# A change to a kernel

A Trainium2 kernel in raw Bass. Each change is traced through the code before it is run; then its result is given, and at the end why.

## The inputs

From the reference program:

~~~python
D_MODEL = 1024
BATCH = 1
SEQ = 512
DEPTH = 2
GRID_W = 64
CTX_LEN = 256
N_MIXERS = 2
HEAD_DIM = 64
N_Q_HEADS = D_MODEL // HEAD_DIM
N_KV_HEADS = N_Q_HEADS // 4
GQA_GROUP = N_Q_HEADS // N_KV_HEADS
Q_DIM = N_Q_HEADS * HEAD_DIM
KV_DIM = N_KV_HEADS * HEAD_DIM
WINDOW = 128
ATTN_BLOCK = 128
ROPE_THETA = 10000.0
ROPE_AXIS_DIM = HEAD_DIM // 2
CONV_WIDTH = 3
D_FF_DENSE = 2816
N_EXPERTS = 8
TOP_K = 2
D_FF_EXPERT = 3584
MOE_BLOCK = 128
LN_EPS = 1e-5
MASK_VALUE = -1e30
DEEPNORM_ALPHA = (2 * DEPTH) ** 0.25
DEEPNORM_BETA = (8 * DEPTH) ** -0.25
N_ATTN_LAYERS = (DEPTH + N_MIXERS - 1) // N_MIXERS
N_CONV_LAYERS = DEPTH // N_MIXERS
N_DENSE_LAYERS = (DEPTH + 1) // 2
N_MOE_LAYERS = DEPTH // 2
kernel_name = 'hybrid_window_gqa_shortconv_moe_dit'
_drawn_inputs = setup_inputs
def setup_inputs(seed: int = 0) -> dict:
    key = jax.random.key(seed)
    ks = jax.random.split(key, 22)
    D = D_MODEL
    def nrm(k, shape, scale):
        return jax.random.normal(k, shape, jnp.float32) * scale
    return {
        'x': nrm(ks[0], (BATCH, SEQ, D), 1.0),
        'c': nrm(ks[1], (BATCH, D), 1.0),
        'ctx': nrm(ks[2], (BATCH, CTX_LEN, D), 1.0),
        'c_ctx': nrm(ks[3], (D,), 1.0),
        'w_mod': nrm(ks[4], (DEPTH, D, 6 * D), 0.5 * D ** -0.5),
        'b_mod': nrm(ks[5], (DEPTH, 6 * D), 0.01),
        'ln_g': 1.0 + nrm(ks[6], (DEPTH, 2, D), 0.02),
        'ln_b': nrm(ks[7], (DEPTH, 2, D), 0.02),
        'attn_w_qkv': nrm(ks[8], (N_ATTN_LAYERS, D, Q_DIM + 2 * KV_DIM), D ** -0.5),
        'attn_w_o': nrm(ks[9], (N_ATTN_LAYERS, Q_DIM, D), Q_DIM ** -0.5 * DEEPNORM_BETA),
        'attn_sink': nrm(ks[10], (N_ATTN_LAYERS, N_Q_HEADS), 0.5),
        'conv_w_in': nrm(ks[11], (N_CONV_LAYERS, D, 3 * D), D ** -0.5),
        'conv_w': nrm(ks[12], (N_CONV_LAYERS, CONV_WIDTH, D), CONV_WIDTH ** -0.5),
        'conv_w_out': nrm(ks[13], (N_CONV_LAYERS, D, D), D ** -0.5 * DEEPNORM_BETA),
        'ffn_w1': nrm(ks[14], (N_DENSE_LAYERS, D, D_FF_DENSE), D ** -0.5),
        'ffn_w3': nrm(ks[15], (N_DENSE_LAYERS, D, D_FF_DENSE), D ** -0.5),
        'ffn_w2': nrm(ks[16], (N_DENSE_LAYERS, D_FF_DENSE, D), D_FF_DENSE ** -0.5 * DEEPNORM_BETA),
        'moe_router': nrm(ks[17], (N_MOE_LAYERS, D, N_EXPERTS), D ** -0.5),
        'moe_w1': nrm(ks[18], (N_MOE_LAYERS, N_EXPERTS, D, D_FF_EXPERT), D ** -0.5),
        'moe_w3': nrm(ks[19], (N_MOE_LAYERS, N_EXPERTS, D, D_FF_EXPERT), D ** -0.5),
        'moe_w2': nrm(ks[20], (N_MOE_LAYERS, N_EXPERTS, D_FF_EXPERT, D), D_FF_EXPERT ** -0.5 * DEEPNORM_BETA),
    }
def setup_inputs(seed=0):
    import zlib
    import numpy as np
    out = dict(_drawn_inputs(seed))
    spreads = {}
    factors = {'ctx': 6.689, 'c_ctx': 3.238, 'b_mod': 6.411, 'attn_sink': 64.0}
    for name, (base, spread) in spreads.items():
        noise = np.random.default_rng([zlib.crc32(name.encode()), seed]).standard_normal(out[name].shape)
        drawn = base * np.exp(spread * noise) if base else spread * noise
        out[name] = __import__('jax').numpy.asarray(drawn.astype(out[name].dtype))
    for name, factor in factors.items():
        out[name] = (out[name] * factor).astype(out[name].dtype)
    return out
~~~

## The kernel

This version passes the check below. Parts that the changes do not touch are left out, as marked.

~~~python
from contextlib import ExitStack, contextmanager
import concourse.bass as bass
from concourse import mybir
F32 = mybir.dt.float32
F32R = mybir.dt.float32r
I32 = mybir.dt.int32
U32 = mybir.dt.uint32
ALU = mybir.AluOpType
ACT = mybir.ActivationFunctionType
AX = mybir.AxisListType
P = 128
D = 1024
KD = D // P
T = 512
CTX = 256
HD = 64
NH = 16
NKV = 4
FF = 2816
NE = 8
FE = 3584
UNIT = 2048
BLK = 128
NBLK = T // BLK
WIN = 3 * BLK
NKEY = CTX + WIN
FF_PARTS = (8, 6, 8)
GROUPS = FE // 512
# ... lines 29 to 34 stand in the diff
SCALE = HD ** -0.5
MASKED = -1e30
DOWN6 = ([0, 1], [2, 3, 4], [5, 6, 7])
NPAIR = NBLK * NH // 2
# ... lines 39 to 50 left out
MOD_A = 8
MOD_E = 12
MOD_B = 4
N_MODB = 7
MOD_AT = {"dn0": 0, "up1": 1, "dn1": 2, "up2": 3, "up2b": 4, "co": 5}
SM = {}
# ... lines 57 to 59 left out
    SM[_n] = (_o, _o + _w)
# ... lines 61 to 63 left out
N_RC = 272
class Turns:
    def __init__(self):
        self.at, self.levels = {}, []
    def n(self, key):
        v = self.at.get(key, 0) + 1
        self.at[key] = v
        for i, per in self.levels:
            if per.get(key):
                v = i * per[key] + v
        return v
    def skip(self, key, k):
        self.at[key] = self.at.get(key, 0) + k
# ... lines 77 to 80 left out
    def loop(self, eng, count, per, start=0):
        before = dict(self.at)
# ... lines 83 to 91 left out
def program(nc, small, xT_in, ctxT_in, rope, maskin, rconst, lnrow, w_mod, w_pre, w_moe, out):
    with ExitStack() as ctx:
        def sem(name):
            return ctx.enter_context(nc.semaphore(name))
        base = 16512
        limit = 229344
        cur = [base]
        def put(name, shape, dt, at=None):
            size = 4
            for s in shape[1:]:
                size *= s
            off = cur[0] if at is None else at
            t = nc.alloc_sbuf_tensor_at(name, shape, dt, offset=off)
            if at is None:
                cur[0] += size
                assert cur[0] <= limit, (name, cur[0])
            else:
# ... lines 109 to 114 stand in the diff
        LO = [put(f"lo{i}", [P, UNIT], F32R) for i in range(3)]
        o_xz = cur[0]
        XZ = put("xz", [P, KD, T], F32)
        o_ah = cur[0]
# ... lines 119 to 125 stand in the diff
        SILC = put("silc", [P, KD, 2], F32)
        IDR = put("idr", [P, P], F32R)
        NRM = put("nrm", [P, NH], F32)
        NM = put("nm", [P, NH], F32)
# ... lines 130 to 134 left out
        cur[0] = (cur[0] + 63) // 64 * 64
        r2 = cur[0]
# ... lines 137 to 174 left out
        XTH = put("xth", [P, KD, CAP], F32R, o_xz)
        XTL = put("xtl", [P, KD, CAP], F32R, o_xz + 8192)
        XR = put("xr", [P, 4, D], F32, r2)
        RAW += [put(f"raw{i}", [P, UNIT], F32, r2 + 16384 + 8192 * (i - 4)) for i in (4, 5)]
        XG = put("xg", [P, 2, D], F32, r2 + 32768)
        HH = put("hh", [P, 2, CAP], F32R, r2 + 40960)
        HL = put("hl", [P, 2, CAP], F32R, r2 + 43008)
        SE = put("se", [P, 2, CAP], F32, r2 + 45056)
        HE = put("he", [P, 2, CAP], F32, r2 + 47104)
# ... lines 184 to 189 left out
        RT = put("rt", [P, N_RC], F32, r2 + 45088)
# ... lines 191 to 207 left out
        OH = put("oh", [P, 2, 4, NE], F32, o + 1504)
        MM = put("mm", [P, 4, NE], F32, o + 1760)
        DD = put("dd", [P, 4, 4], F32, o + 1888)
        PB = put("pb", [P, 4, NE], F32, o + 1952)
        PT1 = put("pt1", [P, 4, NE], F32, o + 2080)
        DF = put("df", [P, 2, 4], F32, o + 2208)
# ... lines 214 to 219 stand in the diff
        GA = put("ga", [P, 2, 4], F32, o + 32)
        RI = put("ri", [P, 16], I32, o + 64)
        assert o + 128 <= limit
        LNR = put("lnr", [P, 2, D], F32, base)
        G2R = put("g2r", [P, D], F32, base + 8192)
        DG = put("dg", [P, KD, P], F32, base + 12288)
        YG = [[put(f"yg{i}{c}", [P, D], F32, base + 16384 + 8192 * i + 4096 * c) for c in range(2)] for i in range(4)]
        ZF = [put(f"zf{i}", [P, D], F32, base + 49152 + 4096 * i) for i in range(4)]
        JUNK = [put(f"junk{i}", [P, D], F32, base + 65536 + 8704 * i) for i in range(2)]
        DGA = put("dga", [P, 8, P], F32, base + 69632)
        ST = put("st", [P, 2, 4], F32, base + 73728)
        STV = put("stv", [P, 4], F32, base + 73760)
        STR = put("str", [P, 4], F32, base + 73792)
# ... lines 233 to 239 stand in the diff
        raw_used = [sem(f"raw_used{i}") for i in range(6)]
        hi_ready = [sem(f"hi_ready{i}") for i in range(6)]
        unit_done = [sem(f"unit_done{i}") for i in range(3)]
        pair_free = [sem(f"pair_free{i}") for i in range(3)]
# ... lines 244 to 261 left out
            "first_half_done", "part_done", "rstd_ready", "shift_ready", "norm_rows", "u_ready", "xn_ready", "t_ready"))
        sg_ready, f_ready, fh_ready, fl_ready = map(sem, ("silu_ready", "f_ready", "fh_ready", "fl_ready"))
        cs_ready, yc_ready = sem("cs_ready"), sem("yc_ready")
        mask_ready, pos_full, gate_in, gate_exp = map(sem, ("choice_ready", "pos_full", "gate_in", "gate_exp"))
# ... lines 266 to 272 stand in the diff
        se_ready, he_ready, hh_ready, hl_ready = map(sem, ("se_ready", "he_ready", "hh_ready", "hl_ready"))
        up_done = [sem("up_first_done"), sem("up_second_done")]
        y_full, ys_a, ys_b, ys_free, y_out = map(sem, ("y_full", "ys_a", "ys_b", "ys_free", "y_out"))
# ... lines 276 to 284 left out
        ident = sm("ident")
        mean_w = sm("mean")
        bmod = sm("bmod").rearrange("p (v t) -> p v t", v=2)
# ... lines 288 to 302 left out
        def ring_per(svs):
            per = {}
            for r in svs:
# ... lines 306 to 312 stand in the diff
                 5: LO5[:].rearrange("p (k n) -> p k n", k=KD)}
        RAW_TURN = {("raw", r): 1 for r in range(6)}
        XT_ORDER = (0, 1, 3, 2)
# ... lines 316 to 354 left out
        def attention_act(act, first_done):
            act.preload_act_table(ACT.Exp)
            for s in range(1, NPAIR + 4):
                p = s - 2
                if 0 <= p < NPAIR:
# ... lines 360 to 362 left out
                    act.activation(PTS[p % 2][:, 0:4, :], turned(0, 4), ACT.Copy).then_inc(pta_ready, 1)
# ... lines 364 to 376 left out
                if q % 2 and q >= 3 and (q - 3) // 2 < NPAIR // 2:
# ... lines 378 to 380 left out
                    act.activation(RROW[t % 2][:], rows_view(), ACT.Copy).then_inc(rrow_ready, 1)
                if s % 2 and s >= 5:
                    t = (s - 5) // 2
                    act.wait_ge(nt_ready, t + 1)
                    act.activation(AH[batch_at(t)], NT[t % 2][:], ACT.Copy).then_inc(oh_ready, 1)
        def attention_dve(dve, tn, late):
# ... lines 387 to 389 left out
            for s in range(NPAIR + 4):
# ... lines 391 to 397 left out
                if s % 2 == 0 and s >= 4 and s // 2 - 2 < NPAIR // 2:
# ... lines 399 to 402 left out
                    dve.tensor_tensor(NT[t % 2][:], out2, RROW[t % 2][:], ALU.mult).then_inc(nt_ready, 1)
# ... lines 404 to 427 left out
        def attention_pe(pe, second_done):
# ... lines 429 to 431 left out
            def scores(s):
# ... lines 433 to 435 left out
                first, last = win[0] * BLK, (win[-1] + 1) * BLK
                def part(f, c, n, keys):
                    rows_ = slice(HD * f, HD * f + HD)
# ... lines 439 to 466 left out
            def row_sums(t):
                pe.wait_ge(rs_ready, t + 1)
                for q in range(2):
                    for f in range(2):
                        h = batch_cols(t).start + 2 * q + f
                        ins = pe.matmul(PSF[HD * f:HD * f + HD, ROWS_AT + q * BLK:ROWS_AT + (q + 1) * BLK],
                                        RS[:, h:h + 1].to_broadcast([P, HD]), ident, start=True, stop=True,
                                        skip_group_check=True, tile_position=(0, HD * f))
# ... lines 475 to 482 left out
            def values(p, chunks):
                b, kp, n = p // 8, p % 8 // 4, n_keys(p)
                for c in chunks:
                    for f in range(2):
# ... lines 487 to 489 left out
                        ins = pe.matmul(PS[HD * f:HD * f + HD, 7, (p % 2) * BLK:(p % 2 + 1) * BLK], v,
                                        PTS[p % 2][:, n * f + c, :], start=(c == 0), stop=(c == n - 1),
                                        skip_group_check=True, tile_position=(0, HD * f))
# ... lines 493 to 531 left out
        def _(sp):
            t = Turns()
            sp.dma_start(SMALL[:], small).then_inc(small_in, 16)
            def load(slot, src):
                sp.wait_ge(raw_used[slot], t.n(("raw", slot)))
                sp.dma_start(RAW[slot][:], src).then_inc(raw_loaded[slot], 16)
# ... lines 538 to 540 left out
            sp.dma_start(CX[:], ctxT_in).then_inc(cxin, 16)
            sp.dma_start(XZ[:], xT_in).then_inc(xin, 16)
            sp.dma_start(MASKF[:], maskin[:, 1, :]).then_inc(mask_in, 16)
            load(1, w_pre[1])
            sp.dma_start(COS[:], rope[:, 0:T]).then_inc(rope_in, 16)
            sp.dma_start(SIN[:], rope[:, T:2 * T]).then_inc(rope_in, 16)
# ... lines 547 to 552 left out
            for name, count, svs in PLAN[2:]:
# ... lines 554 to 559 left out
                else:
                    for j, r in enumerate(svs):
                        load(r, w_pre[u0 + j])
                u0 += count * units
            t.skip(("raw", 3), 1)
            def unit(i):
                return w_moe[bass.ds(i, 1), :, :].rearrange("o p n -> (o p) n") if not isinstance(i, int) else w_moe[i]
# ... lines 567 to 585 stand in the diff
            n_over = sp.value_load(RI[0:1, 11:12], min_val=0, max_val=MAX_OVER)
            with sp.If(n_over > 0):
                with t.loop(sp, n_over, times(RAW_TURN, GROUPS)) as x:
                    e = sp.value_load(RI[0:1, bass.ds(x + 8, 1)], min_val=0, max_val=NE - 1)
                    first_units(e * (6 * GROUPS), (0, 1, 2, 3, 4))
                    with t.loop(sp, GROUPS - 1, RAW_TURN) as g:
                        next_units(e * (6 * GROUPS) + g * 6)
                    load(WHERE[5][0], unit(e * (6 * GROUPS) + (6 * GROUPS - 1)))
            sp.wait_ge(raw_used[WHERE[5][0]], n_over * GROUPS + last_used)
            sp.dma_start(LNR[:], lnrow.rearrange("p (a n) -> p a n", a=2)).then_inc(lnr_in, 16)
            outv = out[0].rearrange("(t p) d -> t p d", p=P)
            for i in range(4):
                sp.wait_ge(out_ready, i + 1)
                sp.dma_start(outv[i], ZF[i][:]).then_inc(out_done, 16)
            sp.wait_ge(out_done, 64)
        @block.gpsimd
        def _(pool):
# ... lines 603 to 605 left out
            with pool.Fori(0, N_ROWS // P) as a:
                pool.dma_start(xg_d[bass.ds(a * P, P), :].rearrange("p (b n) -> p b n", b=2), zeros).then_inc(zeroed, 16)
            with pool.Fori(NE * CAP // P, N_ROWS // P) as a:
                pool.dma_start(yg_d[bass.ds(a * P, P), :].rearrange("p (b n) -> p b n", b=2), zeros).then_inc(zeroed, 16)
            pool.wait_ge(zeroed, ALL_ZEROED)
            pool.wait_ge(ol_ready, 4 * NBLK)
            pool.dma_start(RT[:], rconst).then_inc(rc_in, 16)
# ... lines 613 to 618 left out
            pool.wait_ge(raw_used[3], 1 + 2 + MOD_E // 2)
# ... lines 620 to 622 left out
            for u in range(n_units):
                n, slot = u // MOD_B, u % (2 * MOD_B)
# ... lines 625 to 628 left out
                pool.tensor_tensor(w, w, silc, ALU.mult).then_inc(pool_step, 1)
# ... lines 630 to 634 left out
                pool.tensor_tensor(MSB[:, slot:slot + 1, :], w[:, 0:1, :], w[:, 1:2, :], ALU.add).then_inc(pool_step, 1)
# ... lines 636 to 638 left out
                pool.sem_inc(mod_sums, 1)
            pool.sem_inc(raw_used[3], 1)
            pool.wait_ge(dest_ready, 1)
            for i in range(4):
                pool.wait_ge(ht_ready, i + 1)
                for c in range(2):
                    pool.indirect_dma_start(xg_d[:, :], bass.IndirectOffsetOnAxis(ap=DI[:, c, i:i + 1], axis=0),
                                            HT[:, i, :], None).then_inc(scattered, 16)
            pool.wait_ge(scattered, 16 * 8)
# ... lines 648 to 659 stand in the diff
            with pool.Fori(0, NE - 1) as e:
# ... lines 661 to 678 stand in the diff
            t = Turns()
            def full_split(r, h):
                act.wait_ge(raw_loaded[r], t.n(("raw", r)) * 16)
                act.wait_ge(unit_done[h], t.n(("hs", h)))
                act.activation(HI[h][:], RAW[r][:], ACT.Copy).then_inc(hi_ready[h], 1)
            def done(h):
                act.wait_ge(unit_done[h], t.n(("ud", h)) + 1)
            for s in raw_used:
                act.sem_inc(s, 1)
# ... lines 688 to 693 stand in the diff
            act.sem_inc(ys_a, 1)
            act.wait_ge(small_in, 16)
            act.activation(SILC[:].rearrange("p k v -> p (k v)"), sm("cc"), ACT.Silu)
            act.wait_ge(silp_zero, 1)
            act.activation(SILP[:, :, 0:2], sm("cc").rearrange("p (k v) -> p k v", v=2), ACT.Silu).then_inc(silc_ready, 1)
            act.activation(IDR[:], ident, ACT.Copy).then_inc(idr_ready, 1)
            def mod_row(p):
                act.wait_ge(raw_used[2 * (p % 2) + 1], 2 + p // 2)
                act.activation(MP[p][:], PS[:, p, :], ACT.Copy).then_inc(mrow_ready, 1)
# ... lines 703 to 707 left out
            def mod_part(e):
                act.wait_ge(raw_used[3], 4 + e)
                act.wait_ge(mod_full, 1)
                act.activation(MP[e][:], PS[:, 6, :], ACT.Copy).then_inc(mrow_ready, 1)
# ... lines 712 to 725 left out
            for k in range(KD):
                act.activation(XZ[:, k, :], XZ[:, k, :], ACT.Copy, scale=ALPHA).then_inc(alpha_done, 1)
# ... lines 728 to 730 left out
            act.activation(MASK[:], MASKF[:], ACT.Copy).then_inc(idr_ready, 1)
# ... lines 732 to 737 left out
            def modulated(stage, h, k):
# ... lines 739 to 745 left out
                act.activation(AH[:, k, at], TMP[k % 2][:, at], ACT.Copy).then_inc(ah_ready, 1)
# ... lines 747 to 766 left out
            def high(j):
                r, h = WHERE[j]
                act.wait_ge(raw_loaded[r], t.n(("raw", r)) * 16)
                act.activation(HI_OF[j], raw8(r), ACT.Copy).then_inc(hi_ready[h], 1)
            def gated_tile(b, n, at):
                act.activation(SG[b][:], PS[:, 2 * b, :], ACT.Silu).then_inc(sg_ready, 1)
                act.wait_ge(f_ready, n)
                act.activation(FH[:, at, :].rearrange("p o n -> p (o n)"), TMP[b][:], ACT.Copy).then_inc(fh_ready, 1)
            fl = {"n": 0, "part": 0}
            for name, count, svs in PLAN:
# ... lines 777 to 802 left out
                if name == "conv":
                    def gate_tiles():
                        act.activation(CS[:], PS[:, 0:2, :], ACT.Copy).then_inc(cs_ready, 1)
                    def conv_tiles(i, at):
                        act.wait_ge(yc_ready, i + 1)
                        act.activation(FH[:, at, :], TM2[:], ACT.Copy).then_inc(fh_ready, 1)
# ... lines 809 to 839 left out
                for j, h in enumerate(svs):
# ... lines 841 to 856 left out
                    if name == "kv" and j == 0:
                        act.activation(KC[:].rearrange("p a n -> p (a n)"), PS[:, 2, :], ACT.Copy).then_inc(kv_ready, 1)
                        mod_part(0)
                    if name == "kv" and j == 1:
                        act.activation(VC[:].rearrange("p a n -> p (a n)"), PS[:, 3, :], ACT.Copy).then_inc(kv_ready, 1)
                        act.wait_ge(kv_ready, 2)
                        act.sem_inc(pair_free[1], 1)
                        act.activation(V[:].rearrange("p (b a) n -> p b (a n)", b=2), PS[:, 4:6, :],
                                       ACT.Copy).then_inc(kv_ready, 1)
                        act.wait_ge(kv_ready, 3)
                        act.sem_inc(pair_free[2], 1)
# ... lines 868 to 882 left out
            act.wait_ge(routed, 1)
            act.wait_ge(unit_done[2], t.n(("hs", 2)))
            act.preload_act_table(ACT.Silu)
            def silu(q):
                act.wait_ge(up_done[q], t.n(("up", q)))
# ... lines 888 to 898 stand in the diff
                act.wait_ge(ys_free, r)
                act.activation(YS[:, 0, :].rearrange("p (b n) -> p b n", b=2), PS[:, 4:6, :], ACT.Copy).then_inc(ys_a, 1)
            def group(upto=None):
                silu(0)
                high(0)
                hidden(0)
# ... lines 905 to 917 left out
            def last_group(r):
# ... lines 919 to 922 left out
                hidden(1)
                result(r)
            turn = dict(RAW_TURN)
            turn.update({("up", 0): 1, ("up", 1): 1, "ht": 2})
            turn_e = times(turn, GROUPS)
# ... lines 928 to 933 stand in the diff
                with t.loop(act, GROUPS - 1, turn):
                    group()
                group(e + 1)
            with t.loop(act, GROUPS - 1, turn):
# ... lines 938 to 956 left out
            act.activation(G2R[:].rearrange("p (b n) -> p b n", b=2), PS[:, 0:2, :], ACT.Copy).then_inc(g2_ready, 1)
            for i in range(4):
                act.wait_ge(zf_ready, i + 1)
                act.activation(JUNK[0][:], ZF[i][:], ACT.Copy, scale=1.0 / D, accum_out=ST[:, 0, i:i + 1]).then_inc(st_ready, 1)
                act.activation(JUNK[1][:], ZF[i][:], ACT.Square, scale=D ** -0.5, accum_out=ST[:, 1, i:i + 1]).then_inc(st_ready, 1)
# ... lines 962 to 964 left out
        def _(dve):
            t = Turns()
            def step(ins):
                ins.then_inc(dve_step, 1)
                dve.wait_ge(dve_step, t.n("step"))
            def split(r, h):
                dve.wait_ge(hi_ready[h], t.n(("hs", h)))
                dve.tensor_tensor(LO[h][:], RAW[r][:], HI[h][:].bitcast(F32), ALU.subtract).then_inc(raw_used[r], 1)
# ... lines 973 to 975 left out
            def mod_batch(n):
                first = MOD_A + MOD_E + n * MOD_B
# ... lines 978 to 981 left out
                dve.scalar_tensor_tensor(out=MOD[:, 0, cols_], in0=PS[:, 7, 0:2 * MOD_B], scalar=float(D),
                                         in1=bmod[:, 0, cols_], op0=ALU.mult, op1=ALU.add).then_inc(mod_free, 1)
# ... lines 984 to 990 left out
            dve.tensor_tensor(SEL[:], SEL[:], ident[:, 96:98], ALU.add).then_inc(sel_ready, 1)
            split(0, 0)
            dve.wait_ge(mod_full, t.n("mod"))
            dve.tensor_tensor(MOD[:, :, 0:2 * MOD_A], PS[:, 7, 0:4 * MOD_A].rearrange("p (t v) -> p v t", v=2),
                              bmod[:, :, 0:2 * MOD_A], ALU.add).then_inc(mod_free, 1)
# ... lines 996 to 1001 left out
            for k in range(KD + 1):
                if k < KD:
                    if k >= 2:
                        dve.wait_ge(cxl_ready, k - 1)
                    dve.tensor_scalar(TMP[k % 2][:, 0:CTX], CX[:, k, :], CG[:, k:k + 1], MOD[:, 1, k:k + 1],
                                      ALU.mult, ALU.add).then_inc(ctx_tmp, 1)
                if k >= 1:
                    dve.wait_ge(ctx_tmp, k)
                    dve.wait_ge(cxh_ready, k)
                    dve.tensor_tensor(CXL[:, k - 1, :], TMP[(k - 1) % 2][:, 0:CTX], CXH[:, k - 1, :].bitcast(F32),
                                      ALU.subtract).then_inc(cxl_ready, 1)
            nt = [0]
            def modulate(stage, shift, n_of):
                for k in range(KD):
# ... lines 1016 to 1019 left out
                    dve.tensor_scalar(TMP[k % 2][:], XZ[:, k, :], COEF[:, stage, 0, k:k + 1], shift[:, k:k + 1],
                                      ALU.mult, ALU.add).then_inc(tmp_ready, 1)
# ... lines 1022 to 1178 left out
            for name, count, svs in PLAN:
# ... lines 1180 to 1245 left out
                elif name == "conv":
# ... lines 1247 to 1250 left out
                    def conv_round(i, at, cols_, first):
# ... lines 1252 to 1279 left out
                        dve.tensor_tensor(FL[:, at, :], TM2[:], FH[:, at, :].bitcast(F32),
                                          ALU.subtract).then_inc(fl_ready, 1)
# ... lines 1282 to 1284 left out
                else:
# ... lines 1286 to 1295 left out
                    tiles = DOWN6 if name == "dn1" else [[2 * j, 2 * j + 1] for j in range(4)]
# ... lines 1297 to 1299 left out
                    for j, h in enumerate(svs):
# ... lines 1301 to 1316 left out
                        for k in tiles[j]:
# ... lines 1318 to 1321 left out
                            if lastpart:
# ... lines 1323 to 1325 left out
                                if k % 2:
                                    dve.sem_inc(pair_free[bank // 2], 1)
# ... lines 1328 to 1331 left out
                            else:
                                step(ins)
                                if k % 2:
                                    dve.sem_inc(pair_free[bank // 2], 1)
# ... lines 1336 to 1341 left out
            def by_expert(a):
                return a.rearrange("p (o e) -> p o e", o=1).to_broadcast([P, NBLK, NE])
# ... lines 1344 to 1360 left out
            dve.tensor_tensor(MM[:], OH[:, 0], OH[:, 1], ALU.add).then_inc(mask_ready, 1)
            dve.tensor_tensor(DD[:, 0, :], MX[:, :, 1], MX[:, :, 0], ALU.subtract).then_inc(gate_in, 1)
            def affine_tile(dst, i, first, second):
                src = XR[:, i, :].rearrange("p (b n) -> p b n", b=2)
# ... lines 1365 to 1372 left out
            dve.wait_ge(pos_full, 1)
            step(dve.tensor_copy(RF[:, 0:8], PS[:, 2, 32:40]))
            step(dve.tensor_scalar(OV[:, 0, :], RF[:, 0:8], float(CAP), None, ALU.is_gt))
# ... lines 1376 to 1390 stand in the diff
            step(dve.tensor_copy(RF[:, 11:12], OV[:, 1, 7:8]))
# ... lines 1392 to 1399 stand in the diff
            step(dve.tensor_tensor(GA[:, 1, :], DD[:, 1, :], GA[:, 0, :], ALU.mult))
            dve.wait_ge(spread_full, 4)
            dve.wait_ge(ht_ready, 4)
# ... lines 1403 to 1405 left out
            def gated(q):
                dve.wait_ge(se_ready, t.n("se"))
                dve.tensor_tensor(HE[:], SE[:], up_view(q, 1), ALU.mult).then_inc(he_ready, 1)
            def hidden(q):
                dve.wait_ge(hh_ready, t.n("hh"))
                dve.tensor_tensor(HL[:].rearrange("p a n -> p (a n)"), PS[:, 2 * q, :],
                                  HH[:].rearrange("p a n -> p (a n)").bitcast(F32), ALU.subtract).then_inc(hl_ready, 1)
            def token_tiles(i):
                q = XT_ORDER[i]
                dve.wait_ge(xth_ready, t.n("xth"))
                dve.tensor_tensor(XTL[:, 2 * q:2 * q + 2, :].rearrange("p k n -> p (k n)"), PS[:, q, :],
                                  XTH[:, 2 * q:2 * q + 2, :].rearrange("p k n -> p (k n)").bitcast(F32),
                                  ALU.subtract).then_inc(xtl_ready, 1)
            def result(r):
                dve.wait_ge(y_full, r)
                dve.wait_ge(ys_free, r)
                dve.tensor_copy(YS[:, 1, :].rearrange("p (b n) -> p b n", b=2), PS[:, 6:8, :]).then_inc(ys_b, 1)
# ... lines 1423 to 1451 left out
            dve.sem_inc(ys_b, 1)
# ... lines 1453 to 1515 left out
        def _(pe):
# ... lines 1517 to 1559 left out
            def mod_unit(r, outs):
                pe.wait_ge(raw_loaded[r], t.n(("raw", r)) * 16)
                for k in range(KD):
                    j = 32 * (k % 4)
                    ins = pe.matmul(outs[j:j + 32, :], SILP[:, k, :], raw8(r)[:, k, :], start=(k < 4), stop=(k >= 4),
                                    skip_group_check=True, tile_position=(0, j))
# ... lines 1566 to 1587 left out
            def mod_cols(e):
# ... lines 1589 to 1591 left out
                for c in range(4):
                    at = 4 * e + c
                    ins = pe.matmul(PS[:, 7, at:at + 1], MP[e][:, c * P:(c + 1) * P], SEL[:, 0:1], start=True, stop=True,
                                    skip_group_check=True)
# ... lines 1596 to 1795 left out
            def rows(i):
# ... lines 1797 to 1800 left out
                if i == 2:
                    pe.wait_ge(dest_ready, 1)
# ... lines 1803 to 1806 left out
            def spread(bank, which):
                for k in range(KD):
                    ins = pe.matmul(PS[:, bank + k // 4, (k % 4) * P:(k % 4 + 1) * P],
                                    COEF[:, 3, which, k:k + 1].to_broadcast([P, P]), ident, start=True, stop=True,
                                    skip_group_check=True)
# ... lines 1812 to 1823 left out
            for j in range(4):
                ins = pe.matmul(PS[:, 2, 32:40], ones, MM[:, j, :], start=(j == 0), stop=(j == 3),
                                skip_group_check=True)
# ... lines 1827 to 1833 left out
            pe.wait_ge(routed, 1)
            def arrived(j):
                r, _ = WHERE[j]
                pe.wait_ge(raw_used[r], t.n(("raw", r)) + 1)
            def token_tiles(i):
                q = XT_ORDER[i]
                for k in (2 * q, 2 * q + 1):
                    for s in range(2):
# ... lines 1842 to 1848 stand in the diff
                ks = [k for i in XT_ORDER for k in (2 * i, 2 * i + 1)] if r is not None else list(range(KD))
                for s in range(tiles):
                    cols_ = slice(s * P, (s + 1) * P)
# ... lines 1852 to 1872 stand in the diff
                    for s in range(tiles):
                        cols_ = slice(s * P, (s + 1) * P)
                        for b in range(2):
                            ins = three(PS[:, 4 + 2 * s + b, :], HH[:, k, cols_], HL[:, k, cols_],
                                        hi[:, k, b * 512:(b + 1) * 512], lo[:, k, b * 512:(b + 1) * 512],
                                        first and k == 0, True)
# ... lines 1879 to 1919 stand in the diff
                    pe.wait_ge(xg_in, x * 16 + 16 * (NE + 1))
                    for i in range(4):
                        token_tiles(i)
                    expert(2, x + (NE + 1), False)
            pe.wait_ge(dg_ready, 1)
            for k in range(KD):
                ins = pe.matmul(PS[:, k // 4, (k % 4) * P:(k % 4 + 1) * P], mean_w, DG[:, k, :], start=True, stop=True,
                                skip_group_check=True)
            ins.then_inc(g2_full, 1)
            pe.wait_ge(dga_ready, 1)
            for i in range(4):
# ... lines 1931 to 1933 left out
                for b in range(2):
                    for c in range(2):
                        ins = pe.matmul(PS[:, (2 * i + 2) % 8 + b, :], DGA[:, 2 * i + c, :],
                                        YG[i][c][:, 512 * b:512 * b + 512], start=(c == 0), stop=(c == 1),
                                        skip_group_check=True)
                ins.then_inc(y_mixed, 1)
def kernel(**inputs):
# ... lines 1941 to 1958 left out
    up = np.stack([w1, w3], axis=2).reshape(FF // P, P, UNIT)
# ... lines 1960 to 1970 left out
    for name, count, units in SEGMENTS:
# ... lines 1972 to 1983 left out
    def put(name, v):
        lo, hi = SM[name]
        small[:, lo:hi] = v.reshape(P, hi - lo)
# ... lines 1987 to 2026 left out
~~~

## The check

Each version is built for the chip and then run in the instruction-level simulator with its race detector on. The run must end, and the outputs must be finite and agree with the reference within bounds. A version can fail by a data race, a semaphore race, a deadlock, NaN or inf, wrong values, a read of memory that it has not written, or a refusal by the build. The simulator fills memory that was never written with NaN and refuses most reads of bytes that still belong to an earlier tile.

## Change 1, to the kernel above

~~~diff
--- before.py
+++ after.py
@@ -29,6 +29,10 @@
 CAP = 256
 MAX_OVER = 2 * T // (CAP + 1)
 N_ROWS = (NE + MAX_OVER) * CAP
+PIECE = 32
+PIECE_MAX = 64
+PIECE_ROWS = N_ROWS
+N_PIECED = NE - 1
 ALL_ZEROED = 16 * (N_ROWS + MAX_OVER * CAP) // P
 ALPHA = 4 ** 0.25
 EPS = 1e-5
@@ -109,6 +113,7 @@
                 assert at + size <= limit, (name, at + size)
             return t
         RAW = [put(f"raw{i}", [P, UNIT], F32) for i in range(4)]
+        RAWU = [put(f"raw_up{q}", [P, 2, KD, 256], F32, base + 2 * q * UNIT * 4) for q in range(2)]
         o_hi = cur[0]
         HI = [put(f"hi{i}", [P, UNIT], F32R) for i in range(3)]
         o_lo = cur[0]
@@ -119,7 +124,10 @@
         AH = put("ah", [P, KD, T], F32R)
         o_al = cur[0]
         AL = put("al", [P, KD, T], F32R)
+        o_small = cur[0]
         SMALL = put("small", [P, N_SM], F32)
+        HF = put("hf", [P, 2, PIECE_MAX], F32, o_small + 4 * SM["bmod"][0])
+        assert 2 * PIECE_MAX <= SM["bmod"][1] - SM["bmod"][0]
         MOD = put("mod", [P, 2, 2 * 48], F32)
         COEF = put("coef", [P, 4, 4, KD], F32)
         CG = put("cg", [P, KD], F32)
@@ -214,6 +222,16 @@
         RF = put("rf", [P, 16], F32, o + 2240)
         OV = put("ov", [P, 3, NE], F32, o + 2304)
         ADJ = put("adj", [P, NE], F32, o + 2400)
+        XTF = put("xtf", [P, KD, PIECE_MAX], F32, r2 + 65536)
+        OP = put("op", [P, 2, 4, NE], F32, r2 + 65536)
+        TTF = put("ttf", [P, NE, GROUPS], F32, r2 + 65792)
+        BACK = put("back", [P, 2, 4], U32, o + 2592)
+        PIECE_ADD = put("piece_add", [P, NE], F32, o + 2624)
+        PIECED = put("pieced", [P, NE], F32, o + 2656)
+        INP = put("inp", [P, 4, NE], F32, o + 2688)
+        TT = put("tt", [P, NE * GROUPS], I32, o + 2816)
+        BEFORE = put("before", [P, NE], F32, o + 3040)
+        assert o + 3072 <= r2 + 68608
         YS = put("ys", [P, 2, D], F32, r2 + 68608)
         o = r2 + 68000 // 32 * 32
         DI = put("di", [P, 2, 4], U32, o)
@@ -233,7 +251,7 @@
         SQM = put("sqm", [P, 4], F32, base + 73856)
         PS = ctx.enter_context(nc.psum_tensor("ps", [P, 8, 512], F32))
         xg_d = nc.dram_tensor("dispatched_x", [N_ROWS, D], F32).ap()
-        yg_d = nc.dram_tensor("expert_y", [N_ROWS, D], F32).ap()
+        yg_d = nc.dram_tensor("expert_y", [N_ROWS + NE * PIECE_MAX, D], F32).ap()
         small_in, xin, cxin, rope_in, mask_in, rc_in, lnr_in = map(sem, (
             "small_in", "x_in", "ctx_in", "rope_in", "mask_in", "routing_const_in", "lnrow_in"))
         raw_loaded = [sem(f"raw_loaded{i}") for i in range(6)]
@@ -266,7 +284,8 @@
         wra_ready, wsum_ready, spread_full, ht_ready, xr_ready = map(sem, (
             "router_scaled", "router_sums", "affine_rows_full", "ht_ready", "xr_ready"))
         tr_full, tr_free = sem("rows_full"), sem("rows_free")
-        dest_ready, routed = sem("dest_ready"), sem("routed")
+        dest_ready, routed, back_ready = sem("dest_ready"), sem("routed"), sem("gather_rows_ready")
+        piece_read = [sem(f"piece_read_{n}") for n in ("up_first", "up_second", "down_first", "down_second")]
         zero_ready, zeroed, scattered = sem("zero_ready"), sem("zeroed"), sem("scattered")
         ht_full = sem("ht_full")
         xg_in, xt_full, xth_ready, xtl_ready = map(sem, ("xg_in", "xt_full", "xth_ready", "xtl_ready"))
@@ -306,7 +325,8 @@
                 for key in ("raw", "hs", "ud"):
                     per[(key, r)] = per.get((key, r), 0) + 1
             return per
-        WHERE = {0: (0, 0), 1: (1, 1), 5: (2, 5), 2: (3, 3), 3: (4, 4), 4: (5, 2)}
+        WHERE = {0: (0, 0), 1: (1, 1), 2: (2, 3), 3: (3, 4), 4: (5, 2), 5: (4, 5)}
+        READER = {0: 0, 1: 0, 2: 1, 3: 1, 4: 2, 5: 3}
         HI_OF = {0: HIA[:, 0], 1: HIA[:, 1], 2: HIB[:, 0], 3: HIB[:, 1], 4: HI[2][:].rearrange("p (k n) -> p k n", k=KD),
                  5: HI5[:].rearrange("p (k n) -> p k n", k=KD)}
         LO_OF = {0: LOA[:, 0], 1: LOA[:, 1], 2: LOB[:, 0], 3: LOB[:, 1], 4: LO[2][:].rearrange("p (k n) -> p k n", k=KD),
@@ -567,19 +587,27 @@
             def first_units(at, units):
                 for j in units:
                     load(WHERE[j][0], unit(at + j))
-            def next_units(at):
+            def next_units(at, read=None):
+                def after_piece(j):
+                    if read is not None:
+                        sp.wait_ge(piece_read[READER[j]], read[0] if j == 5 else read[1])
                 for j in (0, 1):
+                    after_piece(j)
                     load(WHERE[j][0], unit(at + (6 + j)))
+                after_piece(5)
                 load(WHERE[5][0], unit(at + 5))
                 for j in (2, 3, 4):
+                    after_piece(j)
                     load(WHERE[j][0], unit(at + (6 + j)))
-            first_units(0, (0, 1, 2))
+            first_units(0, (0, 1, 2, 3))
             sp.wait_ge(stats_full, 5)
-            first_units(0, (3, 4))
+            first_units(0, (4,))
             sp.wait_ge(routed, 1)
             sp.wait_ge(xg_in, 16)
             with t.loop(sp, NE * GROUPS - 1, RAW_TURN) as g:
-                next_units(g * 6)
+                now = sp.value_load(TT[0:1, bass.ds(g, 1)], min_val=1, max_val=NE * GROUPS + 1)
+                then = sp.value_load(TT[0:1, bass.ds(g + 1, 1)], min_val=1, max_val=NE * GROUPS + 1)
+                next_units(g * 6, (now, then))
             load(WHERE[5][0], unit((NE * GROUPS - 1) * 6 + 5))
             last_used = t.n(("raw", WHERE[5][0]))
             t.skip(("raw", WHERE[5][0]), -1)
@@ -648,12 +676,18 @@
             def rows(buf, i):
                 at = slice(i * CAP, (i + 1) * CAP) if isinstance(i, int) else bass.ds(i * CAP, CAP)
                 return buf[at, :].rearrange("(s p) n -> p s n", p=P)
-            def store(i, n):
+            def store(i, n, pieces):
                 pool.wait_ge(ys_a, n + 1)
                 pool.wait_ge(ys_b, n + 1)
                 pool.sem_inc(pool_turn, 1)
                 pool.dma_start(rows(yg_d, i), YS[:]).then_inc(y_out, 16)
-                pool.wait_ge(y_out, n * 16)
+                if pieces:
+                    to = yg_d[bass.ds(i * PIECE_MAX + PIECE_ROWS, PIECE_MAX), :].rearrange("(u t) n -> t u n", t=PIECE)
+                    for c in range(4):
+                        pool.dma_start(to[:, :, c * 256:(c + 1) * 256],
+                                       YS[c * PIECE:(c + 1) * PIECE, 1, 0:512].rearrange("p (u n) -> p u n", u=2)
+                                       ).then_inc(y_out, 16)
+                pool.wait_ge(y_out, n * 80 if pieces else (n + 4 * N_PIECED) * 16)
                 pool.sem_inc(ys_free, 1)
             pool.wait_ge(routed, 1)
             pool.dma_start(XG[:], rows(xg_d, 0)).then_inc(xg_in, 16)
@@ -661,18 +695,19 @@
                 pool.wait_ge(xt_full, e * 4 + 4)
                 pool.sem_inc(pool_turn, 1)
                 pool.dma_start(XG[:], rows(xg_d, e + 1)).then_inc(xg_in, 16)
-                store(e, e + 1)
+                store(e, e + 1, True)
             n_over = pool.value_load(RI[0:1, 11:12], min_val=0, max_val=MAX_OVER)
-            store(NE - 1, NE)
+            store(NE - 1, NE, False)
             with pool.If(n_over > 0):
                 with pool.Fori(0, n_over) as x:
                     pool.dma_start(XG[:], rows(xg_d, x + NE)).then_inc(xg_in, 16)
-                    store(x + NE, x + (NE + 1))
+                    store(x + NE, x + (NE + 1), False)
             pool.sem_inc(y_done, 1)
+            pool.wait_ge(back_ready, 1)
             for i in range(4):
                 for c in range(2):
                     pool.indirect_dma_start(YG[i][c][:, :], None, yg_d[:, :],
-                                            bass.IndirectOffsetOnAxis(ap=DI[:, c, i:i + 1], axis=0)
+                                            bass.IndirectOffsetOnAxis(ap=BACK[:, c, i:i + 1], axis=0)
                                             ).then_inc(yg_in[i], 16)
         @block.scalar
         def _(act):
@@ -688,6 +723,8 @@
             for s in unit_done:
                 act.sem_inc(s, 1)
             for s in pair_free:
+                act.sem_inc(s, 1)
+            for s in piece_read:
                 act.sem_inc(s, 1)
             act.sem_inc(mod_free, 1)
             act.sem_inc(ys_free, 1)
@@ -888,11 +925,15 @@
                 act.activation(SE[:], up_view(q, 0), ACT.Silu).then_inc(se_ready, 1)
             def hidden(q):
                 act.wait_ge(ht_full, t.n("ht"))
-                act.activation(HH[:].rearrange("p a n -> p (a n)"), PS[:, 2 * q, :], ACT.Copy).then_inc(hh_ready, 1)
+                act.activation(HH[:].rearrange("p a n -> p (a n)"), PS[:, 2 * q, :], ACT.Copy)
+                act.activation(HF[:], PS[:, 2 * q, :].rearrange("p (k n) -> p k n", k=2)[:, :, P:P + PIECE_MAX],
+                               ACT.Copy).then_inc(hh_ready, 1)
             def token_tiles(i):
                 q = XT_ORDER[i]
                 act.wait_ge(xt_full, t.n("xt"))
-                act.activation(XTH[:, 2 * q:2 * q + 2, :].rearrange("p k n -> p (k n)"), PS[:, q, :],
+                act.activation(XTH[:, 2 * q:2 * q + 2, :].rearrange("p k n -> p (k n)"), PS[:, q, :], ACT.Copy)
+                act.activation(XTF[:, 2 * q:2 * q + 2, :],
+                               PS[:, q, :].rearrange("p (k n) -> p k n", k=2)[:, :, P:P + PIECE_MAX],
                                ACT.Copy).then_inc(xth_ready, 1)
             def result(r):
                 act.wait_ge(y_full, r)
@@ -928,6 +969,7 @@
             turn_e["xt"] = 4
             for j in (2, 3, 4):
                 high(j)
+            act.wait_ge(back_ready, 1)
             for i in range(4):
                 token_tiles(i)
             with t.loop(act, NE - 1, turn_e) as e:
@@ -1376,15 +1418,16 @@
             step(dve.tensor_tensor_scan(OV[:, 1, :], RT[:, 0:8], OV[:, 0, :], 0.0, ALU.mult, ALU.add))
             step(dve.tensor_scalar(ADJ[:], OV[:, 1, :], float(CAP), float((NE - 2) * CAP), ALU.mult, ALU.add))
             dve.tensor_scalar(PT1[:].rearrange("p t e -> p (t e)"), PS[:, 2, 0:32], float(CAP), None, ALU.is_ge)
+            dve.tensor_scalar(INP[:].rearrange("p t e -> p (t e)"), PS[:, 2, 0:32], float(P), None, ALU.is_ge)
             step(dve.tensor_tensor(ADJ[:], ADJ[:], RT[:, 264:272], ALU.subtract))
             dve.tensor_tensor(PB[:], PS[:, 2, 0:4 * NE].rearrange("p (b e) -> p b e", b=NBLK), by_expert(RT[:, 264:272]),
                               ALU.add)
             step(dve.tensor_tensor(PT1[:], PT1[:], by_expert(ADJ[:]), ALU.mult))
             step(dve.tensor_tensor(PB[:], PB[:], PT1[:], ALU.add))
             for c in range(2):
-                ins = dve.tensor_tensor(OH[:, c], OH[:, c], PB[:], ALU.mult)
+                ins = dve.tensor_tensor(OP[:, c], OH[:, c], PB[:], ALU.mult)
             step(ins)
-            step(dve.tensor_reduce(DF[:], OH[:], AX.X, ALU.add))
+            step(dve.tensor_reduce(DF[:], OP[:], AX.X, ALU.add))
             dve.tensor_copy(DI[:], DF[:]).then_inc(dest_ready, 1)
             for i in range(1, 4):
                 row_tile(i)
@@ -1392,8 +1435,35 @@
             for x in range(MAX_OVER):
                 step(dve.tensor_scalar(OV[:, 2, :], OV[:, 1, :], float(x), None, ALU.is_le))
                 step(dve.tensor_reduce(RF[:, 8 + x:9 + x], OV[:, 2, :], AX.X, ALU.add))
-            step(dve.tensor_copy(RI[:, 0:12], RF[:, 0:12]))
+            counts = RF[:, 0:8]
+            iota = RT[:, 256:264]
+            dve.tensor_scalar(PIECED[:], counts, float(P), None, ALU.is_gt)
+            dve.tensor_scalar(BEFORE[:], counts, float(P + PIECE), None, ALU.is_gt)
+            step(dve.tensor_scalar(PIECE_ADD[:], iota, float(PIECE_MAX - CAP), float(PIECE_ROWS - P), ALU.mult, ALU.add))
+            step(dve.tensor_tensor(BEFORE[:], BEFORE[:], PIECED[:], ALU.add))
+            step(dve.scalar_tensor_tensor(out=PIECED[:], in0=counts, scalar=float(P + PIECE_MAX), in1=PIECED[:],
+                                          op0=ALU.is_le, op1=ALU.mult))
+            step(dve.scalar_tensor_tensor(out=PIECED[:], in0=iota, scalar=float(N_PIECED), in1=PIECED[:],
+                                          op0=ALU.is_lt, op1=ALU.mult))
+            step(dve.scalar_tensor_tensor(out=counts, in0=counts, scalar=float(P + PIECE_MAX), in1=BEFORE[:],
+                                          op0=ALU.is_gt, op1=ALU.add))
+            dve.tensor_copy(RI[:, 0:12], RF[:, 0:12])
+            step(dve.tensor_tensor_scan(BEFORE[:], RT[:, 0:8], PIECED[:], 0.0, ALU.mult, ALU.add))
+            dve.tensor_tensor(TTF[:], PIECED[:].rearrange("p (e o) -> p e o", o=1).to_broadcast([P, NE, GROUPS]),
+                              iota[:, 0:GROUPS].rearrange("p (o g) -> p o g", o=1).to_broadcast([P, NE, GROUPS]), ALU.mult)
+            step(dve.tensor_tensor(BEFORE[:], BEFORE[:], PIECED[:], ALU.subtract))
+            step(dve.tensor_scalar(BEFORE[:], BEFORE[:], float(GROUPS), 1.0, ALU.mult, ALU.add))
+            step(dve.tensor_tensor(TT[:].rearrange("p (e g) -> p e g", e=NE), TTF[:],
+                                   BEFORE[:].rearrange("p (e o) -> p e o", o=1).to_broadcast([P, NE, GROUPS]), ALU.add))
             dve.sem_inc(routed, 1)
+            step(dve.tensor_tensor(PIECE_ADD[:], PIECE_ADD[:], PIECED[:], ALU.mult))
+            step(dve.tensor_tensor(INP[:], INP[:], by_expert(PIECE_ADD[:]), ALU.mult))
+            step(dve.tensor_tensor(PB[:], PB[:], INP[:], ALU.add))
+            for c in range(2):
+                ins = dve.tensor_tensor(OP[:, c], OH[:, c], PB[:], ALU.mult)
+            step(ins)
+            step(dve.tensor_reduce(DF[:], OP[:], AX.X, ALU.add))
+            dve.tensor_copy(BACK[:], DF[:]).then_inc(back_ready, 1)
             dve.wait_ge(gate_exp, 1)
             step(dve.tensor_scalar(DD[:, 2, :], DD[:, 1, :], 1.0, None, ALU.add))
             step(dve.reciprocal(GA[:, 0, :], DD[:, 2, :]))
@@ -1842,7 +1912,17 @@
                         ins = pe.transpose(PS[:, q, (k % 2) * CAP + s * P:(k % 2) * CAP + (s + 1) * P],
                                            XG[:, s, k * P:(k + 1) * P], ident)
                 ins.then_inc(xt_full, 1)
-            def up(q, tiles, r=None, hidden=None):
+            def piece_up(q, pieces):
+                outs = PS[:, 2 * q + 1, :].rearrange("p (a n) -> p a n", a=2)
+                for u in range(pieces):
+                    for k in range(KD):
+                        for j in range(4):
+                            ins = pe.matmul(outs[PIECE * j:PIECE * (j + 1), :, 64 * u:64 * u + 64],
+                                            XTF[:, k, PIECE * u:PIECE * (u + 1)], RAWU[q][:, :, k, 64 * j:64 * j + 64],
+                                            start=(k == 0), stop=(k == KD - 1), skip_group_check=True,
+                                            tile_position=(0, PIECE * j))
+                ins.then_inc(piece_read[q], 1)
+            def up(q, tiles, r=None, hidden=None, pieces=0):
                 for j in (2 * q, 2 * q + 1):
                     arrived(j)
                 hi, lo = ((HIA, LOA), (HIB, LOB))[q]
@@ -1852,21 +1932,42 @@
                     for i, k in enumerate(ks):
                         if r is not None and s == 0 and i % 2 == 0:
                             pe.wait_ge(xtl_ready, r * 4 - (3 - i // 2))
+                        if pieces and i == (0 if r is None else KD - 1):
+                            piece_up(q, pieces)
                         ins = three(PS[:, 2 * q + s, :], XTH[:, k, cols_], XTL[:, k, cols_],
                                     hi[:, :, k, :], lo[:, :, k, :], i == 0, i == KD - 1)
                         if hidden is not None and (s, i) == (0, 2):
-                            turn_hidden(hidden, tiles)
+                            turn_hidden(hidden, tiles, pieces)
                 ins.then_inc(up_done[q], 1)
-            def turn_hidden(q, tiles):
+            def turn_hidden(q, tiles, pieces=0):
                 pe.wait_ge(he_ready, t.n("he"))
                 for k in range(2):
                     for s in range(tiles):
                         ins = pe.transpose(PS[:, 2 * q, k * CAP + s * P:k * CAP + (s + 1) * P],
                                            HE[:, s, k * P:(k + 1) * P], ident)
+                for u in range(pieces):
+                    for h in range(2):
+                        rows_ = slice(64 * h, 64 * h + 64)
+                        ins = pe.matmul(PS[rows_, 2 * q, :].rearrange("p (k n) -> p k n", k=2)[:, :, P + PIECE * u:P + PIECE * (u + 1)],
+                                        HE[:, 1, 64 * u:64 * u + 64],
+                                        ident.rearrange("p (k h n) -> p k h n", k=2, h=2)[:, :, h, :], start=True, stop=True,
+                                        skip_group_check=True, tile_position=(0, 64 * h))
                 ins.then_inc(ht_full, 1)
-            def down(q, tiles, first=False):
+            def piece_down(q, pieces, first):
+                w = RAW[WHERE[4 + q][0]][:].rearrange("p (k n) -> p k n", k=2)
+                for u in range(pieces):
+                    for k in range(2):
+                        for c in range(4):
+                            ins = pe.matmul(PS[PIECE * c:PIECE * (c + 1), 6, 256 * u:256 * u + 256],
+                                            HF[:, k, PIECE * u:PIECE * (u + 1)], w[:, k, 256 * c:256 * c + 256],
+                                            start=(first and k == 0), stop=True, skip_group_check=True,
+                                            tile_position=(0, PIECE * c))
+                ins.then_inc(piece_read[2 + q], 1)
+            def down(q, tiles, first=False, pieces=0):
                 arrived(4 + q)
                 pe.wait_ge(hl_ready, t.n("hl"))
+                if pieces:
+                    piece_down(q, pieces, first)
                 hi = (HI[2], HI5)[q][:].rearrange("p (k n) -> p k n", k=2)
                 lo = (LO[2], LO5)[q][:].rearrange("p (k n) -> p k n", k=2)
                 for k in range(2):
@@ -1879,41 +1980,55 @@
                 return ins
             turn = {("raw", r): 1 for r in range(6)}
             turn.update({"he": 2, "hl": 2})
-            def expert(tiles, r, more):
-                up(0, tiles, r)
-                up(1, tiles, hidden=0)
+            def expert(tiles, r, more, pieces=0):
+                up(0, tiles, r, pieces=pieces)
+                up(1, tiles, hidden=0, pieces=pieces)
                 pe.wait_ge(ys_a, r)
                 pe.wait_ge(ys_b, r)
-                down(0, tiles, True)
-                turn_hidden(1, tiles)
+                down(0, tiles, True, pieces)
+                turn_hidden(1, tiles, pieces)
                 with t.loop(pe, GROUPS - 1, turn):
-                    up(0, tiles)
-                    down(1, tiles)
-                    turn_hidden(0, tiles)
-                    up(1, tiles)
-                    down(0, tiles)
-                    turn_hidden(1, tiles)
+                    up(0, tiles, pieces=pieces)
+                    down(1, tiles, pieces=pieces)
+                    turn_hidden(0, tiles, pieces)
+                    up(1, tiles, pieces=pieces)
+                    down(0, tiles, pieces=pieces)
+                    turn_hidden(1, tiles, pieces)
                 if more:
                     pe.wait_ge(xg_in, r * 16 + 16)
                     for i in range(3):
                         token_tiles(i)
-                down(1, tiles).then_inc(y_full, 1)
+                down(1, tiles, pieces=pieces).then_inc(y_full, 1)
                 if more:
                     token_tiles(3)
-            def either(e, r, more):
-                count = pe.value_load(RI[0:1, bass.ds(e, 1)], min_val=0, max_val=T)
+            def kind_of(e):
+                return pe.value_load(RI[0:1, bass.ds(e, 1)], min_val=0, max_val=3)
+            def pieced(e, r):
+                kind = kind_of(e)
                 saved = dict(t.at)
-                with pe.If(count < P + 1):
-                    expert(1, r, more)
+                with pe.If(kind < 1):
+                    expert(1, r, True)
+                for n in (1, 2):
+                    t.at = dict(saved)
+                    with pe.If(kind == n):
+                        expert(1, r, True, n)
+                t.at = dict(saved)
+                with pe.If(kind > 2):
+                    expert(2, r, True)
+            def whole(e, r):
+                kind = kind_of(e)
+                saved = dict(t.at)
+                with pe.If(kind < 1):
+                    expert(1, r, False)
                 t.at = saved
-                with pe.If(count > P):
-                    expert(2, r, more)
+                with pe.If(kind > 0):
+                    expert(2, r, False)
             pe.wait_ge(xg_in, 16)
             for i in range(4):
                 token_tiles(i)
             with t.loop(pe, NE - 1, times(turn, GROUPS)) as e:
-                either(e, e + 1, True)
-            either(NE - 1, NE, False)
+                pieced(e, e + 1)
+            whole(NE - 1, NE)
             n_over = pe.value_load(RI[0:1, 11:12], min_val=0, max_val=MAX_OVER)
             with pe.If(n_over > 0):
                 with t.loop(pe, n_over, times(turn, GROUPS)) as x:
~~~

### Trace

1. The diff, in order.
   - Constants PIECE 32, PIECE_MAX 64, N_PIECED 7.
   - RAWU views over `raw0..3`; HF over `bmod`.
   - XTF and OP at `r2 + 65536`, TTF at `r2 + 65792`; BACK, PIECE_ADD, PIECED, INP, TT and BEFORE from `o + 2592`.
   - `yg_d` grows by NE * 64 rows; semaphores `back_ready` and `piece_read[4]`.
   - WHERE is permuted and READER added.
   - Sync: TT loads and `piece_read` waits. Pool: `store` gets four more DMAs, and gathers go through BACK.
   - ACT: increments of `piece_read`, writes of HF and XTF, a `back_ready` wait.
   - DVE: OP replaces the in-place OH, then kinds, TT and BACK.
   - PE: `piece_up`, `piece_down`, more transposes, a four-way `If`.

2. RAWU: `raw_up0` starts at `base`, `raw_up1` at base + 2*2048*4 = base + 16384. Each is 2*8*256*4 = 16384 bytes, so they cover RAW0-1 and RAW2-3. The new WHERE puts units 0, 1 in slots 0, 1 and units 2, 3 in slots 2, 3, so the views hold the right pairs. Unit 4 is in slot 5 and unit 5 in slot 4, and `piece_down` uses `RAW[WHERE[4 + q][0]]`. Consistent.

3. Does a refill overtake a piece's read? Sync waits `piece_read[READER[j]]` at `now` for unit 5 and `then` for the others. The four semaphores start at 1 from ACT. For a pieced expert TT[g] = 1 + 7*before + g. At g = 0 in expert 0, pieced, `then` = 2, that is, one piece_up for group 0; unit 5 of group 0 goes to slot 4 and needs 1. For an unpieced expert TT is flat and no increment is expected. The waits match the increments, with one per group per reader.

4. Pool counts: each pieced store adds 5*16 = 80 to `y_out`, and it waits `n * 80`. For n = 8, `(8 + 28) * 16` = 576 = 7*80 + 16. Exact. Stores run for all seven experts whatever the kind, so the count does not depend on data.

5. Space: where is `o`? Its assignment is left out, but the printed lines pin it. DI, GA and RI occupy r2 + 68000 to r2 + 68128, and GA and RI stay live through the expert loop. BACK to BEFORE run from o + 2592 to o + 3072, and `assert o + 3072 <= r2 + 68608` caps o at r2 + 65536. There o + 2592 = r2 + 68128, exactly past RI, and ADJ ends at o + 2432 = r2 + 67968, below DI. A smaller o by less than 608 bytes would put BACK to BEFORE across DI, GA or RI, and the region below belongs to the large expert buffers. So o = r2 + 65536 is what the lines support.

6. XTF is then [P, 8, 64] fp32, 2048 bytes, at o to o + 2048. Printed names inside: OP (o to o + 256), TTF (o + 256 to o + 480), OH (o + 1504), MM (o + 1760), DD (o + 1888 to o + 1952), and the first 96 bytes of PB (o + 1952). Who still uses them when ACT writes XTF? ACT runs `act.wait_ge(back_ready, 1)` and then `token_tiles`. On DVE, the last reads of OP, OH and PB precede `dve.tensor_copy(BACK[:], DF[:]).then_inc(back_ready, 1)`, each behind a `step`. Those close.

7. DD does not close that way. After the `back_ready` increment DVE goes on:
   `dve.wait_ge(gate_exp, 1)`, `tensor_scalar(DD[:, 2, :], DD[:, 1, :], 1.0, ...)`, `reciprocal(GA[:, 0, :], DD[:, 2, :])`, `tensor_tensor(GA[:, 1, :], DD[:, 1, :], GA[:, 0, :])`.
   These read DD[:, 1] at o + 1904 to o + 1920 and write and read DD[:, 2] at o + 1920 to o + 1936.

8. Does ACT write those bytes? XTF row k = 7 is o + 1792 to o + 2048, columns 0 to 63. `token_tiles(2)` has q = XT_ORDER[2] = 3 and writes `XTF[:, 6:8, :]`, all 64 columns, so DD lies in columns 24 to 39 of k = 7. Same partitions, same bytes.

9. What orders ACT's third tile after DVE's last DD access? ACT's waits are `routed`, `unit_done[2]`, `raw_loaded` in `high`, `back_ready` = 1 and `xt_full` = 3. `back_ready` and `routed` are raised before the DD lines. `xt_full` comes from PE, whose `token_tiles` follows, in the printed lines, `routed` and `xg_in`; `xg_in` comes from Pool, also behind `routed`. None of the waits named here is itself raised by a DVE instruction after `reciprocal` or the GA multiply. `gate_exp` orders ACT's exponential before DVE, the opposite direction. The Trainium skill's architecture page says the engines run in parallel and synchronize only through semaphores, and that unsynced access to the same memory is a hazard. No printed wait orders this pair. The XG DMA's latency probably puts the DVE work earlier in time, but time is not an order.

10. Remaining places: `piece_down`. Its loop is u, k, c with `start=(first and k == 0)`, on bank 6, columns 256*u. For pieces = 2 in the first group: u = 0 k = 0 starts, k = 1 adds, then u = 1 k = 0 starts in the same bank and quadrant. The Trainium skill's PSUM page says such a first matmul clears the bits over the whole 2 KiB bank in the written quadrants, not just its own columns. So columns 0-255 are left with clear bits, and the next `piece_down`'s u = 0 k = 0 matmul, without a start, overwrites the sum of group 0's first half. An expert with 161 to 192 tokens (kind 2, expert below 7) would lose half of one group for piece u = 0. The fault depends on the routing counts, which the lines do not give.

11. `piece_up`: u = 1 starts only after u = 0 is complete within the call, and nothing accumulates to it later. Its columns 64*u inside each 256-wide half of bank 2q + 1 match what `up_view` presumably reads at s = 1; the definition is left out. Tile positions are (0, 32j), with output at partitions 32j, legal.

12. HF over `bmod`: 2*64 = 128 columns of at least 192 (`MOD` has 2*96). Its last `bmod` reader is in the modulation batches, before `spread`. `ident` is a different SMALL range. HF and HH are written back to back by ACT and only the second increments; ACT is a FIFO queue and no added line reads HH before `hh_ready`.

13. Weighing: the DD/XTF overlap is met in the first token tiles, on every input, ahead of any `piece_down`. The cleared written-bits in bank 6 come later and only for some counts. The forecast is a data race on DD's bytes between ACT's XTF write and DVE's gate arithmetic, with wrong values as the second risk.

Verdict before the run: it fails with a data race (chance of passing: 10 in 100).

### Result

The version read memory that it had not written, or went out of bounds.

~~~text
RuntimeError: Attempt to read data for sbuf tensor raw_up0_53 (id: 10) accessed memory that's potentially conflicting with
  - raw0_49 (line 108, 
~~~

## Trying a fix

The message says that a read through `raw_up0` met bytes that conflict with `raw0`, allocated at line 108; the rest is cut. The change laid `RAWU[0]` at `base` over slots 0 and 1. Sync loads `RAW[slot]`, so `raw0` owns the bytes, but `piece_up` reads `RAWU[q]`. Step 2 checked only addresses. `RAWU[1]` repeats the slip for slots 2 and 3. The repair reads each slot by its own name, as `piece_down` does. One matmul cannot span two tensors, so the halves are split, `a` outside `k`: each sum ends before the other's `start` clears the bank's bits. Two faults that steps 7 to 10 describe may stand behind it, and the patch changes both places too: `back_ready` precedes the `DD` reads, and `u == 1` restarts bank 6.

~~~diff
--- before.py
+++ after.py
@@ -114,5 +114,4 @@
             return t
         RAW = [put(f"raw{i}", [P, UNIT], F32) for i in range(4)]
-        RAWU = [put(f"raw_up{q}", [P, 2, KD, 256], F32, base + 2 * q * UNIT * 4) for q in range(2)]
         o_hi = cur[0]
         HI = [put(f"hi{i}", [P, UNIT], F32R) for i in range(3)]
@@ -1464,9 +1463,10 @@
             step(ins)
             step(dve.tensor_reduce(DF[:], OP[:], AX.X, ALU.add))
-            dve.tensor_copy(BACK[:], DF[:]).then_inc(back_ready, 1)
+            dve.tensor_copy(BACK[:], DF[:])
             dve.wait_ge(gate_exp, 1)
             step(dve.tensor_scalar(DD[:, 2, :], DD[:, 1, :], 1.0, None, ALU.add))
             step(dve.reciprocal(GA[:, 0, :], DD[:, 2, :]))
             step(dve.tensor_tensor(GA[:, 1, :], DD[:, 1, :], GA[:, 0, :], ALU.mult))
+            dve.sem_inc(back_ready, 1)
             dve.wait_ge(spread_full, 4)
             dve.wait_ge(ht_ready, 4)
@@ -1916,10 +1916,12 @@
                 outs = PS[:, 2 * q + 1, :].rearrange("p (a n) -> p a n", a=2)
                 for u in range(pieces):
-                    for k in range(KD):
-                        for j in range(4):
-                            ins = pe.matmul(outs[PIECE * j:PIECE * (j + 1), :, 64 * u:64 * u + 64],
-                                            XTF[:, k, PIECE * u:PIECE * (u + 1)], RAWU[q][:, :, k, 64 * j:64 * j + 64],
-                                            start=(k == 0), stop=(k == KD - 1), skip_group_check=True,
-                                            tile_position=(0, PIECE * j))
+                    for a in range(2):
+                        w = raw8(WHERE[2 * q + a][0])
+                        for k in range(KD):
+                            for j in range(4):
+                                ins = pe.matmul(outs[PIECE * j:PIECE * (j + 1), a, 64 * u:64 * u + 64],
+                                                XTF[:, k, PIECE * u:PIECE * (u + 1)], w[:, k, 64 * j:64 * j + 64],
+                                                start=(k == 0), stop=(k == KD - 1), skip_group_check=True,
+                                                tile_position=(0, PIECE * j))
                 ins.then_inc(piece_read[q], 1)
             def up(q, tiles, r=None, hidden=None, pieces=0):
@@ -1961,5 +1963,5 @@
                             ins = pe.matmul(PS[PIECE * c:PIECE * (c + 1), 6, 256 * u:256 * u + 256],
                                             HF[:, k, PIECE * u:PIECE * (u + 1)], w[:, k, 256 * c:256 * c + 256],
-                                            start=(first and k == 0), stop=True, skip_group_check=True,
+                                            start=(first and u == 0 and k == 0), stop=True, skip_group_check=True,
                                             tile_position=(0, PIECE * c))
                 ins.then_inc(piece_read[2 + q], 1)
~~~

Both halves are now read through the names that the loads write, and `piece_read` still rises once per call. The later `back_ready` puts the last `DD` access before `XTF`; it would deadlock only if ACT raised `gate_exp` after its own wait, which is unlikely but rests on left-out lines. Bank 6 is cleared once, so both column halves accumulate. The main remaining risk is another overlap among the left-out tiles below `OH`, or an unprinted view. Chance of passing: 68 in 100.

The patched version passed the check.

The run confirms that reading each slot under its own name satisfies the check (not run on a chip). For the refused read the patch only quiets the check: by the code the same bytes are read, at the same places in the order. It doubles the matmuls in `piece_up`, each over half the columns. The `back_ready` and `u == 0` hunks had no run alone, so "Two faults" is not proven. The first rests on step 5's guess at the left-out `o`, and may add needless order. `raw8` is a left-out helper.

## Why change 1 failed

The check refuses most reads of bytes that still belong to another tile, and it judges by the name that wrote them. Before the change `split` and `full_split` read a loaded slot through `RAW`, the name its DMA writes; `high` and `mod_unit` read it through `raw8`, whose definition is left out. By the code, a chip would have read the right weights at this point: `arrived(j)` waits on `raw_used`, which `split` raises after reading the slot (the expert loop's own lines are left out), and a refill waits on `piece_read`.

The trace in hindsight. Step 2 stopped at addresses: "the views hold the right pairs". It took equal bytes for a legal read and never asked which line writes them under the view's name.

Step 5 is an inference. `assert o + 3072 <= r2 + 68608` gives only an upper bound for `o`, and "the region below belongs to the large expert buffers" was not shown for all of it. Steps 6 to 9 and the forecast in step 13 rest on that value. The refused read at `i == KD - 1` comes after all four `XTF` writes, and the printed part of the failing run's message names no race; whether a race would be reported at once is not printed. The patched version orders the pair, so its pass does not settle the question.

Step 10's fault follows from the printed `start` and the zero region, but only for a kind-2 expert. Whether the inputs produce one is not printed, and no run tested that hunk alone.

To carry over. When a change adds a second tensor at the address of an existing one, check for each read, through either name, that the bytes were last written under the name that reads them. Agreement of address and layout does not satisfy this checker.
